# A change to a kernel

A Trainium2 kernel in raw Bass. Each change is traced through the code before it is run; then its result is given, and at the end why.

## The inputs

From the reference program:

~~~python
D_MODEL = 2048
BATCH = 1
SEQ = 256
DEPTH = 1
DEC_BATCH = 1
DEC_SEQ = 64
PAST_LEN = 256
CHUNK = 64
N_HEADS = 8
QK_NOPE = 128
ROPE_DIM = 64
V_DIM = 128
Q_LORA = 512
KV_LORA = 512
ATTN_W = N_HEADS * V_DIM
CONV_CH = D_MODEL - ATTN_W
D_MIX = ATTN_W + CONV_CH
CONV_W = 3
D_IN = Q_LORA + KV_LORA + ROPE_DIM + 3 * CONV_CH
IN_SPLITS = (Q_LORA, Q_LORA + KV_LORA, Q_LORA + KV_LORA + ROPE_DIM,
             Q_LORA + KV_LORA + ROPE_DIM + CONV_CH, Q_LORA + KV_LORA + ROPE_DIM + 2 * CONV_CH)
N_GROUPS = 4
EXPERTS_PER_GROUP = 8
N_EXPERTS = N_GROUPS * EXPERTS_PER_GROUP
TOP_K = 2
D_FF_EXPERT = 512
MOE_BLOCK = 128
QBLK = 128
ROPE_THETA = 10000.0
EPS = 1e-6
ATTN_SCALE = (QK_NOPE + ROPE_DIM) ** -0.5
kernel_name = 'hymba_mla_shortconv_hiermoe_stream_step'
~~~

The reference program's inputs, by name, type and shape:

~~~text
x_prompt: float32 [1, 256, 2048]
x_sample: float32 [1, 64, 2048]
cache_kv_latent: float32 [1, 1, 256, 512]
cache_k_rope: float32 [1, 1, 256, 64]
state_conv: float32 [1, 1, 2, 1024]
norm_mix: float32 [1, 2048]
w_in: float32 [1, 2048, 4160]
norm_q: float32 [1, 512]
w_uq: float32 [1, 512, 1536]
norm_kv: float32 [1, 512]
w_uk: float32 [1, 512, 8, 128]
w_uv: float32 [1, 512, 8, 128]
conv_w: float32 [1, 3, 1024]
norm_attn_out: float32 [1, 1024]
norm_conv_out: float32 [1, 1024]
w_o: float32 [1, 2048, 2048]
norm_ffn: float32 [1, 2048]
w_router_group: float32 [1, 2048, 4]
b_router_group: float32 [1, 4]
w_router_expert: float32 [1, 2048, 4, 8]
b_router_expert: float32 [1, 4, 8]
w_gate: float32 [1, 32, 2048, 512]
w_up: float32 [1, 32, 2048, 512]
w_down: float32 [1, 32, 512, 2048]
norm_final: float32 [2048]
~~~

## The kernel

This version passes the check below. Parts that the changes do not touch are left out, as marked.

~~~python
from contextlib import ExitStack
import concourse.bass as bass
from concourse import mybir
F32 = mybir.dt.float32
F32R = mybir.dt.float32r
I32 = mybir.dt.int32
U32 = mybir.dt.uint32
ALU = mybir.AluOpType
ACT = mybir.ActivationFunctionType
AX = mybir.AxisListType.X
P = 128
D = 2048
SEQ, DEC, PAST = 256, 64, 256
T = SEQ + DEC
TILES = ((0, 128), (128, 128), (256, 64))
# ... lines 16 to 22 left out
KC = D // P
LC = QL // P
KEYS = T + PAST
G, EPG = 4, 8
NE = G * EPG
FF = 512
B = 32
MAXB = -(-T // B)
EPS = 1e-6
SCALE = float(QKD) ** -0.5
SLOTS = 6
SLOT = 4096
RB = 6
SSQ_BANK, ACC_BANK = 6, 7
NEG = -3.0e38
C_ID, C_ROT, C_TRI, C_DUP, C_DROT = 0, 128, 256, 384, 512
C_FOLD, C_THR, C_IOTA, C_COS = 640, 704, 704 + MAXB, 704 + MAXB + P
C_SIN = C_COS + T
C_ALL = C_SIN + T
P_MIX, P_Q, P_KV, P_CONV, P_AO, P_CO, P_ST = 0, 16, 20, 24, 48, 56, 64
P_ALL = 80
# ... lines 44 to 46 left out
def slot_of_item(n):
    return n % SPLIT_SLOTS if n < W_PAIR else n % SLOTS
def projections():
    p = [(f"cq{m}", W_CQ + m // 2, P * (m % 2), P) for m in range(LC)]
    p += [(f"ckv{m}", W_KV + m // 2, P * (m % 2), P) for m in range(LC)]
    p += [("kr", W_KR, 0, ROPE)]
    for j in range(NCH // 2):
        p += [(f"{name}{2 * j + i}", W_CONV + 3 * j + k, P * i, P) for k, name in enumerate("ChB") for i in range(2)]
    return p
# ... lines 56 to 62 stand in the diff
        jobs += [(f"C{2 * j + k}", "act") for k in range(2)]
        jobs += [(f"h{2 * j + k}", "dve") for k in range(2)]
        jobs += [(f"B{2 * j + k}", "dve") for k in range(2)]
        if j == 0:
            jobs += [("okv0", "act"), ("okv1", "act"), ("okv2", "act"), ("okr", "act")]
    jobs += [(f"V{t}_{v}", "act") for t in range(5) for v in range(2)]
    jobs += [("ulast", "act")]
# ... lines 70 to 86 left out
def trunk_layer_kernel(nc: bass.Bass, a):
    jobs = psum_jobs()
    job_index = {name: i for i, (name, _) in enumerate(jobs)}
    drain_count = {}
    for name, engine in jobs:
        drain_count[name] = 1 + sum(1 for n, e in jobs[:job_index[name]] if e == engine)
    splits = projections()
    split_index = {name: u for u, (name, _, _, _) in enumerate(splits)}
    with ExitStack() as ctx:
        def sb(name, shape, dt=F32):
            return ctx.enter_context(nc.sbuf_tensor(name, shape, dt))
        def sem(name):
            return ctx.enter_context(nc.semaphore(name))
# ... lines 100 to 109 left out
        xT_lo = nc.alloc_sbuf_tensor_at("xT_lo", [P, KC, T], F32R, offset=hreg_at)
        xT_hi = nc.alloc_sbuf_tensor_at("xT_hi", [P, KC, T], F32R, offset=hreg_at + 4 * 3 * D)
# ... lines 112 to 115 left out
        const = sb("const", [P, C_ALL])
        par = sb("par", [P, P_ALL])
        ones = sb("ones", [P, P])
        work = sb("work", [P, 5160])
        small = sb("small", [P, 64])
        tables = sb("tables", [1, 3, NE], I32)
        ps = ctx.enter_context(nc.psum_tensor("ps", [P, 8, 512], F32))
# ... lines 123 to 127 left out
        xT_raw = work[:, 3456:4480].rearrange("p (b c t) -> p b c t", b=2, c=4)
# ... lines 129 to 142 left out
        eps_col = small[:, 62:63]
# ... lines 144 to 148 left out
        par_rows = work[0:P_ALL, 1280:1280 + P]
# ... lines 150 to 162 left out
        brow = cq[:, :, :].rearrange("p c t -> p (c t)")[:, 576:612]
# ... lines 164 to 168 left out
        hsum, hsd, hrs = (work[:, w0 + 12 + 3 * k:w0 + 15 + 3 * k] for k in range(3))
        w0 += 24
        lg = work[:, w0:w0 + 24].rearrange("p (i g) -> p i g", i=3)
        le = work[:, w0 + 24:w0 + 120].rearrange("p (i e) -> p i e", i=3)
        m8 = work[:, w0 + 120:w0 + 144].rearrange("p (i e) -> p i e", i=3)
        v8 = work[:, w0 + 144:w0 + 168].rearrange("p (i e) -> p i e", i=3)
        el = work[:, w0 + 168:w0 + 192].rearrange("p (i e) -> p i e", i=3)
# ... lines 176 to 179 left out
        eid = work[:, w0 + 246:w0 + 252].rearrange("p (i k) -> p i k", i=3)
        gate = work[:, w0 + 252:w0 + 258].rearrange("p (i k) -> p i k", i=3)
        dest, rank, high, place, placex = (
            work[:, w0 + 258 + 6 * k:w0 + 264 + 6 * k].rearrange("p (i k) -> p i k", i=3) for k in range(5))
        w0 += 288
        hot = work[:, w0:w0 + 192].rearrange("p (i k e) -> p i k e", i=3, k=2)
        hot2 = work[:, w0 + 192:w0 + 288].rearrange("p (i e) -> p i e", i=3)
        slot_of = work[:, w0 + 288:w0 + 384].rearrange("p (i e) -> p i e", i=3)
        prod_flat = work[:, w0 + 384:w0 + 576]
        prod = work[:, w0 + 384:w0 + 576].rearrange("p (i k e) -> p i k e", i=3, k=2)
        cmp = work[:, w0 + 576:w0 + 576 + NE * (MAXB - 1)].rearrange("p (e j) -> p e j", e=NE)
        w0 += 576 + NE * (MAXB - 1)
        extra, xincl, xexcl = (work[:, w0 + NE * k:w0 + NE * k + NE] for k in range(3))
        w0 += 3 * NE
        i8 = sb("i8", [P, 2, 3, 8], U32)
# ... lines 195 to 202 left out
        xx = mflat[:, 4160:4672].rearrange("p (c j s) -> p c j s", c=4, j=4)
        gTx = mflat[0:B, 4672:4992]
        cqflat = cq[:, :, :].rearrange("p c t -> p (c t)")
        yx = [work[0:B, 0:512], work[0:B, 512:1024], cqflat[0:B, 0:512], cqflat[0:B, 512:1024]]
        eq = work[:, 2560:3328].rearrange("p (i k s) -> p i k s", i=3, k=2)
        pick = work[:, 3328:3712].rearrange("p (i s) -> p i s", i=3)
        pickr = work[:, 3712:4096].rearrange("p (i s) -> p i s", i=3)
        gpick = work[:, 4096:4480].rearrange("p (i s) -> p i s", i=3)
        eqx = work[:, 4480:4672].rearrange("p (i k s) -> p i k s", i=3, k=2)
# ... lines 212 to 218 stand in the diff
        drained = {"act": sem("drained_act"), "dve": sem("drained_dve")}
        s_ones = sem("s_ones")
        xT_hi_ready, xT_lo_ready = sem("xT_hi_ready"), sem("xT_lo_ready")
        w_hi_ready, w_lo_ready = sem("w_hi_ready"), sem("w_lo_ready")
        x_squared, x_rooted, x_scaled = sem("x_squared"), sem("x_rooted"), sem("x_scaled")
        ssq_full, rooted, normed = sem("ssq_full"), sem("rooted"), sem("normed")
        kr_ready, conv_squared, heads_summed = sem("kr_ready"), sem("conv_squared"), sem("heads_summed")
        sq_summed, pool_step = sem("sq_summed"), sem("pool_step")
        ulast_ready = sem("ulast_ready")
        q_ready, max_ready, p_ready = sem("q_ready"), sem("max_ready"), sem("p_ready")
        wo_half_used = sem("wo_half_used")
        s_xagain, s_router, s_gffn, s_gfin = sem("s_xagain"), sem("s_router"), sem("s_gffn"), sem("s_gfin")
        hg_ready, h_squared, logits_full = sem("hg_ready"), sem("h_squared"), sem("logits_full")
        hot_ready, route_in, route_act, route_pe = sem("hot_ready"), sem("route_in"), sem("route_act"), sem("route_pe")
# ... lines 233 to 245 stand in the diff
        s_out, s_stage, s_final = sem("s_out"), sem("s_stage"), sem("s_final")
        xp, xs = a["x_prompt"][0], a["x_sample"][0]
        x_src = (xp[0:128, :], xp[128:256, :], xs)
# ... lines 249 to 253 left out
        def bank(name):
            return ps[:, job_index[name] % RB, :]
        def full(name):
            return job_index[name] + 1
        def claim(pe, name):
            n = job_index[name] - RB
            if n >= 0:
                before, engine = jobs[n]
                pe.wait_ge(drained[engine], drain_count[before])
# ... lines 263 to 269 left out
        def w_raw(u, half):
            _, n, col, width = splits[u]
# ... lines 272 to 311 left out
        def late_loads(sp):
            sp.wait_ge(psum_full, full(f"K{H - 1}_1"))
            for i in range(4):
                v = a["w_router_group"][0].rearrange("(i p c) e -> i p c e", p=P, c=4)
                sp.dma_start(wr[:, 4 * i:4 * i + 4, 0:G], v[i]).then_inc(s_router, 16)
                v = a["w_router_expert"][0].rearrange("(i p c) g e -> i p c (g e)", p=P, c=4)
                sp.dma_start(wr[:, 4 * i:4 * i + 4, G:G + NE], v[i]).then_inc(s_router, 16)
            sp.dma_start(brow[:, 0:G], a["b_router_group"].to_broadcast([P, G])).then_inc(s_router, 16)
            sp.dma_start(brow[:, G:G + NE],
                         a["b_router_expert"].rearrange("a g e -> a (g e)").to_broadcast([P, NE])).then_inc(s_router, 16)
            sp.dma_start(gain, a["norm_ffn"].to_broadcast([P, D])).then_inc(s_gffn, 16)
            sp.wait_ge(psum_full, full(f"PV{H - 1}"))
            sp.wait_ge(s_stage, 64)
            sp.wait_ge(ssq_full, 4)
            for i, (t0, tn) in enumerate(TILES):
                sp.dma_start(xtile[0:tn, i, :], x_src[i]).then_inc(s_xagain, 16)
# ... lines 328 to 333 left out
        def wait_slot_free(sp, last):
            if last in split_index:
                sp.wait_ge(w_lo_ready, 2 * split_index[last] + 2)
            elif last.startswith("half"):
                sp.wait_ge(wo_half_used, int(last[4:]) + 1)
            else:
                sp.wait_ge(psum_full, full(last))
        block = ctx.enter_context(nc.Block())
# ... lines 342 to 350 stand in the diff
                elif n >= SPLIT_SLOTS:
                    sp.wait_ge(psum_full, full(splits[-1][0]))
                for dst, src in parts:
                    sp.dma_start(dst, src).then_inc(slot_full[slot_of_item(n)], 16)
                if n == W_O + 5:
                    late_loads(sp)
            for i in range(SLOTS):
                wait_slot_free(sp, used_by[holder[i]])
                for dst, src in expert_slot(i, a["w_gate"][0, 0], a["w_up"][0, 0], a["w_down"][0, 0]):
                    sp.dma_start(dst, src).then_inc(slot_full[i], 16)
# ... lines 361 to 368 stand in the diff
                        sp.dma_start(dst, src).then_inc(slot_full[i], 16)
            for i, (t0, tn) in enumerate(TILES):
                sp.wait_ge(fin_ready, i + 1)
                out = a["y_prompt"][0][t0:t0 + tn, :] if i < 2 else a["y_sample"][0]
                sp.dma_start(out, xtile[0:tn, i, :]).then_inc(s_final, 16)
            sp.wait_ge(s_final, 48)
            sp.wait_ge(s_out, 64)
# ... lines 376 to 381 stand in the diff
                               a["cache_k_rope"][0, 0].rearrange("(i p) r -> p i r", p=P)).then_inc(s_cache, 16)
            steps = [0]
            for which, (squares, last) in enumerate(((sq_q, "cq3"), (sq_kv, "ckv3"))):
                pool.wait_ge(drained["act"], drain_count[last])
                for m in range(1, LC):
                    ins = pool.tensor_tensor(squares[:, 0, :], squares[:, 0, :], squares[:, m, :], ALU.add)
# ... lines 388 to 397 left out
            def running_sum(acc, count, ready, summed):
                for c in range(count):
                    ready(c)
                    src = sq[:, c % 2, :]
                    if c:
                        pool.wait_ge(summed, c)
                        ins = pool.tensor_tensor(acc, acc, src, ALU.add)
# ... lines 405 to 409 left out
            for s, name in enumerate(("conv_prompt", "conv_sample")):
# ... lines 411 to 416 left out
            pool.dma_start(gain, a["norm_final"].rearrange("(a d) -> a d", a=1).to_broadcast([P, D])).then_inc(s_gfin, 16)
        @block.tensor
        def _(pe):
# ... lines 420 to 430 stand in the diff
                        last = pe.transpose(b[:, c * tn:(c + 1) * tn], xnorm[i][0:tn, f:f + P], ident[0:tn, 0:tn])
                    last.then_inc(psum_full, 1)
            def project(name):
                b = claim(pe, name)
                u = split_index[name]
                width = splits[u][3]
# ... lines 437 to 442 stand in the diff
                    pe.matmul(out, hi, xT_lo[:, c, :], start=False, stop=False)
                    last = pe.matmul(out, lo, xT_hi[:, c, :], start=False, stop=c == KC - 1)
                last.then_inc(psum_full, 1)
# ... lines 446 to 452 stand in the diff
                project(f"ckv{m}")
                if m == 1:
                    pe.wait_ge(s_ones, 2)
                    sum_squares(sq_summed, 1, sq_q[:, 0, :], SSQ_BANK)
            project("kr")
            pe.wait_ge(s_cache, 48)
# ... lines 459 to 468 left out
            for name, col in (("krdup", C_DUP), ("krrot", C_DROT)):
                pe.matmul(claim(pe, name)[:, 0:T], const[0:ROPE, col:col + P], kraw, start=True, stop=True).then_inc(psum_full, 1)
# ... lines 471 to 575 left out
            def output(n):
                b = [claim(pe, f"wo{n}_{i}") for i in range(3)]
                for half in range(2):
# ... lines 579 to 582 left out
                    for j in range(8):
# ... lines 584 to 589 left out
                        first, final = half == 0 and j == 0, half == 1 and j == 7
# ... lines 591 to 609 left out
            def router_logits(n, i):
                tn = TILES[i][1]
                pe.wait_ge(drained["act"], drain_count[f"rt{n}_{i}"])
# ... lines 613 to 632 left out
            tri = const[:, C_TRI:C_TRI + P]
            b = ps[:, SSQ_BANK, :]
            pe.matmul(b[:, 0:32], tri, hot2[:, 0, :], start=True, stop=True)
            pe.matmul(b[:, 32:64], ones[:, :], hot2[:, 0, :], start=True, stop=False)
# ... lines 637 to 643 stand in the diff
            def gather(pk, cols, signal):
                for i, (t0, tn) in enumerate(TILES):
                    for j in range(4):
                        last = pe.matmul(ps[B * j:B * (j + 1), 0, :], pk[0:tn, i, cols],
                                         xn[0:tn, i, 4 * j:4 * j + 4, :].rearrange("t c q -> t (c q)"), start=i == 0, stop=i == 2)
                last.then_inc(signal, 1)
            def gathered_T(signal):
                for c in range(4):
                    last = pe.transpose(ps[:, 1, P * c:P * (c + 1)], gsb[:, P * c:P * (c + 1)], ident)
                last.then_inc(signal, 1)
            def gates_T(src, width, signal):
                for i, (t0, tn) in enumerate(TILES):
                    last = pe.transpose(ps[0:width, 0, t0:t0 + tn], src[0:tn, i, :], ident[0:tn, 0:tn])
                last.then_inc(signal, 1)
            def gate_up(x, s):
                w = ring[:, s, :].rearrange("p (m c n) -> p m c n", m=2, c=4)
                for c in (0, 2):
                    for m in range(2):
                        for o in range(2):
                            r = B * (2 * m + o)
                            last = pe.matmul(ps[r:r + B, 2, :], x[:, c + o, s, :], w[:, m, c + o, :],
                                             start=s == 0 and c == 0, stop=s == 3 and c == 2)
                return last
            def fold(signal):
                for c in range(4):
                    last = pe.matmul(ps[:, 3, 64 * c:64 * c + 64], hsb[:, c, :], const[:, C_FOLD:C_FOLD + 64], start=True, stop=True)
                last.then_inc(signal, 1)
            def down(s):
                w = ring[:, s, :].rearrange("p (c n) -> p c n", c=2)
                for c in range(2):
                    for j in range(4):
                        last = pe.matmul(ps[B * j:B * (j + 1), 4, :], hT[:, 2 * (s - 4) + c, :], w[:, c, 512 * j:512 * j + 512],
                                         start=s == 4 and c == 0, stop=s == 5 and c == 1)
                return last
            def combine(gates, rows, full_sem, free_sem, value):
                for u in range(12):
                    i, n = u // 4, u % 4
                    t0, tn = TILES[i]
                    if u >= 3:
                        pe.wait_ge(free_sem, value(u - 2))
                    pe.matmul(ps[0:tn, 5 + u % 3, :], gates[:, t0:t0 + tn], rows[n], start=True, stop=True).then_inc(full_sem, 1)
            def extra_blocks(q, comb_before, e):
                count = pe.value_load(tables[0:1, 1, bass.ds(e, 1)], min_val=1, max_val=MAXB)
                with pe.If(count > 1):
                    before = pe.value_load(tables[0:1, 0, bass.ds(e, 1)], min_val=0, max_val=64)
                    with pe.Fori(1, count) as k:
                        x = before + k
                        pe.wait_ge(x_pick, x)
                        pe.wait_ge(gt_copied, q + 1)
                        gather(pickrx, slice(0, B), x_gathered)
# ... lines 694 to 717 stand in the diff
            gathered_T(transposed)
            pe.wait_ge(routed, 3)
            with pe.Fori(0, NE // 4) as q:
                comb_before = q * 12 + 1
                for b in range(4):
                    e = q * 4 + b
                    pe.wait_ge(xg_ready, e + 1)
                    for s in range(4):
                        pe.wait_ge(slot_full[s], e * 32 + expert_count(s))
                        gate_up(xg, s).then_inc(weights_used, 1)
                    if b == 3:
                        pe.wait_ge(pick_ready, q + 2)
                    cols = slice(B * ((b + 1) % 4), B * ((b + 1) % 4) + B)
                    if b == 1:
                        pe.wait_ge(gt_copied, q + 1)
                    gather(pickr, cols, gathered)
                    pe.wait_ge(h_copied, e + 1)
                    fold(folded)
# ... lines 736 to 741 stand in the diff
                        pe.wait_ge(slot_full[s], e * 32 + expert_count(s))
                        if s == 4 and b:
                            pe.wait_ge(y_copied, e)
                        down(s).then_inc(weights_used, 1)
# ... lines 746 to 748 left out
                drained_extra = pe.value_load(tables[0:1, 2, bass.ds(q * 4 + 3, 1)], min_val=12, max_val=12 * 64)
                pe.wait_ge(x_added, drained_extra)
                combine(gT, [yg[:, 512 * n:512 * n + 512] for n in range(4)], comb_full, comb_added, lambda v: q * 12 + (v + 1))
        @block.scalar
        def _(act):
# ... lines 754 to 767 stand in the diff
                act.wait_ge(x_squared, i + 1)
                act.activation(xsd[0:tn, i:i + 1], xss[0:tn, i:i + 1], ACT.Sqrt, bias=eps_col[0:tn, :], scale=1.0 / D).then_inc(x_rooted, 1)
            act.wait_ge(psum_full, full("par"))
            drain("par", act.copy(par[:, :], bank("par")[:, 0:P_ALL]))
            def split_hi(u):
                if u >= len(splits):
                    return
                _, n, _, width = splits[u]
                act.wait_ge(slot_full[slot_of_item(n)], slot_count(n))
                if u >= 2:
# ... lines 778 to 789 stand in the diff
                for m in range(LC):
                    split_hi(split_index[f"{name}{m}"] + 2)
                    if name == "ckv" and m == 3:
                        act.wait_ge(ssq_full, 1)
                        root_of("q", ps[:, SSQ_BANK, 0:T], QL)
                    act.wait_ge(psum_full, full(f"{name}{m}"))
                    act.copy(dst[:, m, 0:T], bank(f"{name}{m}")[:, 0:T])
                    drain("", act.activation(sqd[:, m, :], bank(f"{name}{m}")[:, 0:T], ACT.Square))
# ... lines 798 to 801 left out
            drain("kr", act.copy(kraw, bank("kr")[0:ROPE, 0:T]))
            for i in range(2):
                act.wait_ge(psum_full, full(f"cc{i}"))
                drain("cc", act.copy(ckv[:, :, T + P * i:T + P * (i + 1)], bank(f"cc{i}").rearrange("p (c k) -> p c k", c=LC)))
            act.wait_ge(psum_full, full("ckr"))
            drain("ckr", act.copy(krt[:, T:T + 256], bank("ckr")[:, 0:256]))
            def conv_square(c):
                act.wait_ge(drained["dve"], drain_count[f"B{c}"])
# ... lines 810 to 812 left out
            for j in range(NCH // 2):
                for i in range(2):
# ... lines 815 to 818 left out
                    drain("C", act.copy(csb[:, i, :], bank(f"C{2 * j + i}")[:, 0:T]))
# ... lines 820 to 910 left out
            act.activation(hsd, hsum, ACT.Sqrt, bias=eps_col[:, :], scale=1.0 / D).then_inc(route_act, 1)
# ... lines 912 to 915 left out
            def copy_gathered(src_full, value, signal):
                act.wait_ge(src_full, value)
                act.copy(gsb, ps[:, 0, :]).then_inc(signal, 1)
            def copy_xT(dst, src_full, value, signal):
                act.wait_ge(src_full, value)
                act.copy(dst.rearrange("p c j s -> p (c j s)"), ps[:, 1, :]).then_inc(signal, 1)
            def copy_gate_up(signal):
                act.copy(hsb.rearrange("p c q -> p q c"), ps[:, 2, :].rearrange("p (q c) -> p q c", c=4)).then_inc(signal, 1)
            def silu(signal):
                act.activation(sil, ps[:, 3, 0:256].rearrange("p (c m s) -> p c m s", c=4, m=2)[:, :, 0, :], ACT.Silu).then_inc(signal, 1)
            def copy_result(rows, signal):
                for j in range(4):
                    last = act.copy(rows[j], ps[B * j:B * (j + 1), 4, :])
                last.then_inc(signal, 1)
            def extra_blocks(e):
                count = act.value_load(tables[0:1, 1, bass.ds(e, 1)], min_val=1, max_val=MAXB)
                with act.If(count > 1):
                    before = act.value_load(tables[0:1, 0, bass.ds(e, 1)], min_val=0, max_val=64)
                    with act.Fori(1, count) as k:
                        x = before + k
                        copy_gathered(x_gathered, x, x_copied)
                        copy_xT(xx, x_transposed, x, x_ready)
# ... lines 938 to 948 stand in the diff
            act.wait_ge(routed, 3)
            with act.Fori(0, NE // 4) as q:
                for b in range(4):
# ... lines 952 to 958 left out
                    if b == 0:
                        act.wait_ge(gt_full, q + 1)
                        act.wait_ge(comb_added, q * 12 + 1)
                        act.copy(gT, ps[:, 0, 0:T]).then_inc(gt_copied, 1)
# ... lines 963 to 967 left out
            for i, (t0, tn) in enumerate(TILES):
                act.wait_ge(comb_added, 12 * (NE // 4 - 1) + 4 * (i + 1) + 1)
                act.activation(r2[0:tn, D * i:D * (i + 1)], xtile[0:tn, i, :], ACT.Square, accum_out=xss[0:tn, i:i + 1]).then_inc(fin_squared, 1)
                act.wait_ge(fin_squared, i + 1)
                act.activation(xsd[0:tn, i:i + 1], xss[0:tn, i:i + 1], ACT.Sqrt, bias=eps_col[0:tn, :], scale=1.0 / D).then_inc(fin_rooted, 1)
        @block.vector
        def _(dve):
            step = [0]
            def link(ins):
                step[0] += 1
                ins.then_inc(dve_step, 1)
                dve.wait_ge(dve_step, step[0])
            def drain(name, ins):
                ins.then_inc(drained["dve"], 1)
            dve.memset(ones[:, :], 1.0).then_inc(s_ones, 1)
            dve.memset(eps_col, EPS).then_inc(s_ones, 1)
            def scale_x(i):
                tn = TILES[i][1]
# ... lines 986 to 1008 stand in the diff
                width = splits[u][3]
                for half in range(2):
                    dve.wait_ge(w_hi_ready, 2 * u + half + 1)
                    f = slice(8 * half, 8 * half + 8)
                    dve.tensor_tensor(w_lo[:, u % 2, f, 0:width], w_raw(u, half), w_hi[:, u % 2, f, 0:width].bitcast(F32),
                                      ALU.subtract).then_inc(w_lo_ready, 1)
            scale_x(0)
# ... lines 1016 to 1025 stand in the diff
                dve.wait_ge(rooted, which)
                link(dve.reciprocal(rs, rs))
                for m, dst in enumerate(chunks):
                    dve.scalar_tensor_tensor(dst, dst, par[:, gains + m:gains + m + 1], rs, ALU.mult, ALU.mult).then_inc(normed, 1)
            def rotate(out, plain, swapped, a_, b_, name):
                if name == "krrot":
                    dve.wait_ge(psum_full, full("krdup"))
                    drain("krdup", dve.tensor_tensor(a_, plain, cos, ALU.mult))
# ... lines 1034 to 1036 left out
                drain(name, dve.tensor_tensor(b_, swapped, sin, ALU.mult))
# ... lines 1038 to 1042 left out
            rotate(krt[:, 0:T], bank("krdup")[:, 0:T], bank("krrot")[:, 0:T], rot_a, rot_b, "krrot").then_inc(kr_ready, 1)
# ... lines 1044 to 1064 left out
                drain("B", dve.tensor_tensor(mix[:, 8 + c, SEQ:T], b[:, SEQ:T], cv[:, SEQ + 2:UE - 2], ALU.mult))
# ... lines 1066 to 1132 left out
            for n in range(4):
                f = slice(512 * n, 512 * n + 512)
                for i, (t0, tn) in enumerate(TILES):
# ... lines 1136 to 1138 left out
                    if i < 2:
                        drain(name, dve.tensor_tensor(h, b, h, ALU.add))
                    else:
                        link(dve.tensor_tensor(h, b[0:64, :], h, ALU.add))
                        drain(name, dve.tensor_tensor(h, b[64:128, :], h, ALU.add))
                    dve.wait_ge(drained["dve"], drain_count[name])
                    dve.tensor_tensor(xn[0:tn, i, 4 * n:4 * n + 4, :].rearrange("t c q -> t q c"),
                                      h.rearrange("t (q c) -> t q c", c=4), gain[0:tn, f].rearrange("t (q c) -> t q c", c=4),
                                      ALU.mult).then_inc(hg_ready, 1)
            dve.wait_ge(h_squared, 12)
            dve.tensor_reduce(hsum, hss, AX, ALU.add).then_inc(route_in, 1)
            dve.wait_ge(route_act, 1)
            link(dve.reciprocal(hrs, hsd))
            link(dve.memset(lg, NEG))
            dve.wait_ge(logits_full, 12)
# ... lines 1154 to 1164 stand in the diff
            link(dve.tensor_tensor(ghot, iota[:, 0:G].unsqueeze(1).to_broadcast([P, 3, G]),
                                   gidx.unsqueeze(2).to_broadcast([P, 3, G]), ALU.is_equal))
            gsel = prod_flat[:, 0:96].rearrange("p (i g e) -> p i g e", i=3, g=G)
            link(dve.tensor_tensor(gsel, le.rearrange("p i (g e) -> p i g e", g=G),
# ... lines 1169 to 1176 stand in the diff
            link(dve.tensor_tensor(hot, iota.unsqueeze(1).unsqueeze(1).to_broadcast([P, 3, 2, NE]),
                                   eid.unsqueeze(3).to_broadcast([P, 3, 2, NE]), ALU.is_equal))
            dve.tensor_tensor(hot2, hot[:, :, 0, :], hot[:, :, 1, :], ALU.add).then_inc(hot_ready, 1)
            dve.wait_ge(route_act, 2)
            link(dve.tensor_reduce(gsum, gx, AX, ALU.add))
            link(dve.reciprocal(gp, gsum))
            dve.wait_ge(route_act, 3)
            link(dve.tensor_scalar(den, ev, 1.0, None, ALU.add))
            link(dve.reciprocal(rden, den))
            link(dve.tensor_tensor(gate[:, :, 0], gp, rden, ALU.mult))
# ... lines 1187 to 1216 stand in the diff
                    tn = TILES[i][1]
                    dve.wait_ge(full_sem, value(u + 1))
                    h = xtile[0:tn, i, 512 * n:512 * n + 512]
                    dve.tensor_tensor(h, ps[0:tn, 5 + u % 3, :], h, ALU.add).then_inc(signal, 1)
# ... lines 1221 to 1227 stand in the diff
                    before = dve.value_load(tables[0:1, 0, bass.ds(e, 1)], min_val=0, max_val=64)
                    with dve.Fori(1, count) as k:
                        x = before + k
                        done = [0]
                        def link_x(ins):
                            done[0] += 1
# ... lines 1234 to 1249 stand in the diff
                def link_q(ins):
                    done[0] += 1
                    ins.then_inc(blk_step, 1)
                    dve.wait_ge(blk_step, q * links + done[0])
                for b in range(4):
                    e = q * 4 + b
                    link_q(dve.tensor_copy(dest, placex))
                    link_q(dve.tensor_scalar(placex, placex, -512.0, None, ALU.add))
                    if b == 3:
# ... lines 1259 to 1265 stand in the diff
                assert done[0] == links, done
                add_results(comb_full, lambda v: q * 12 + v, comb_added)
            dve.wait_ge(s_gfin, 16)
            for i, (t0, tn) in enumerate(TILES):
                dve.wait_ge(fin_rooted, i + 1)
                link(dve.reciprocal(xrs[0:tn, i:i + 1], xsd[0:tn, i:i + 1]))
                dve.scalar_tensor_tensor(xtile[0:tn, i, :], xtile[0:tn, i, :], xrs[0:tn, i:i + 1], gain[0:tn, :],
                                         ALU.mult, ALU.mult).then_inc(fin_ready, 1)
# ... lines 1274 to 1319 left out
~~~

## The check

Each version is built for the chip and then run in the instruction-level simulator with its race detector on. The run must end, and the outputs must be finite and agree with the reference within bounds. A version can fail by a data race, a semaphore race, a deadlock, NaN or inf, wrong values, a read of memory that it has not written, or a refusal by the build. The simulator fills memory that was never written with NaN and refuses most reads of bytes that still belong to an earlier tile.

## Change 1, to the kernel above

~~~diff
--- before.py
+++ after.py
@@ -56,7 +56,7 @@
 KT = ((0, 128), (128, 128), (256, 128), (384, 128), (512, 64))
 def psum_jobs():
     jobs = [("par", "act")]
-    jobs += [(f"xt{i}_{k}", "dve") for i in range(3) for k in range(4)]
+    jobs += [(f"xt{i}_{k}", "dve") for k in range(4) for i in range(3)]
     jobs += [(f"cq{m}", "act") for m in range(LC)] + [(f"ckv{m}", "act") for m in range(LC)]
     jobs += [("kr", "act"), ("cc0", "act"), ("cc1", "act"), ("ckr", "act"), ("krdup", "dve"), ("krrot", "dve")]
     for j in range(NCH // 2):
@@ -212,7 +212,7 @@
         pickx = work[:, 4672:4768].rearrange("p (i s) -> p i s", i=3)
         pickrx = work[:, 4768:4864].rearrange("p (i s) -> p i s", i=3)
         gpickx = work[:, 4864:4960].rearrange("p (i s) -> p i s", i=3)
-        s_const, s_par, s_cache = sem("s_const"), sem("s_par"), sem("s_cache")
+        s_const, s_par, s_par_pool, s_cache = sem("s_const"), sem("s_par"), sem("s_par_pool"), sem("s_cache")
         s_x = [sem(f"s_x{i}") for i in range(3)]
         slot_full = [sem(f"slot_full{i}") for i in range(SLOTS)]
         psum_full = sem("psum_full")
@@ -233,13 +233,14 @@
         routed = sem("routed")
         dve_step = sem("dve_step")
         conv_summed = sem("conv_summed")
+        gates_ready, x_gates = sem("gates_ready"), sem("x_gates")
         pick_ready, gathered, g_copied, transposed = sem("pick_ready"), sem("gathered"), sem("g_copied"), sem("transposed")
         xg_ready, weights_used, h_copied, folded = sem("xg_ready"), sem("weights_used"), sem("h_copied"), sem("folded")
         silu_ready, hT_ready, y_copied = sem("silu_ready"), sem("hT_ready"), sem("y_copied")
         gt_full, gt_copied, comb_full, comb_added = sem("gt_full"), sem("gt_copied"), sem("comb_full"), sem("comb_added")
         x_pick, x_gathered, x_copied, x_transposed = sem("x_pick"), sem("x_gathered"), sem("x_copied"), sem("x_transposed")
-        x_ready, x_gu, x_hcopied, x_folded = sem("x_ready"), sem("x_gu"), sem("x_hcopied"), sem("x_folded")
-        x_silu, x_hT, x_ycopied, extra_done = sem("x_silu"), sem("x_hT"), sem("x_ycopied"), sem("extra_done")
+        x_ready, x_hcopied, x_folded = sem("x_ready"), sem("x_hcopied"), sem("x_folded")
+        x_silu, x_hT, x_ycopied, extra_used = sem("x_silu"), sem("x_hT"), sem("x_ycopied"), sem("extra_used")
         x_gtfull, x_gtcopied, x_full, x_added = sem("x_gtfull"), sem("x_gtcopied"), sem("x_full"), sem("x_added")
         blk_step, x_step = sem("blk_step"), sem("x_step")
         fin_squared, fin_rooted, fin_ready = sem("fin_squared"), sem("fin_rooted"), sem("fin_ready")
@@ -342,9 +343,9 @@
         @block.sync
         def _(sp):
             sp.dma_start(xtile[:, 0, :], x_src[0]).then_inc(s_x[0], 16)
-            sp.dma_start(const[:, :], a["const"]).then_inc(s_const, 16)
             sp.dma_start(xtile[:, 1, :], x_src[1]).then_inc(s_x[1], 16)
             sp.dma_start(xtile[0:64, 2, :], x_src[2]).then_inc(s_x[2], 16)
+            sp.dma_start(const[:, :], a["const"]).then_inc(s_const, 16)
             for n, parts, _ in w1:
                 if item_before[n] is not None:
                     wait_slot_free(sp, used_by[item_before[n]])
@@ -361,8 +362,8 @@
             sp.wait_ge(routed, 3)
             with sp.Fori(1, NE) as e:
                 before = sp.value_load(tables[0:1, 0, bass.ds(e, 1)], min_val=0, max_val=64)
-                sp.wait_ge(extra_done, before + 1)
                 for i in range(SLOTS):
+                    sp.wait_ge(extra_used, before * SLOTS + (i + 1))
                     sp.wait_ge(weights_used, e * SLOTS + (i + 1 - SLOTS))
                     w = [a[k][0, bass.ds(e, 1)].rearrange("a b c -> (a b) c") for k in ("w_gate", "w_up", "w_down")]
                     for dst, src in expert_slot(i, *w):
@@ -376,6 +377,11 @@
             sp.wait_ge(s_stage, 64)
         @block.gpsimd
         def _(pool):
+            pool.dma_start(par_rows[P_CO:P_CO + 8, :], a["norm_conv_out"].rearrange("a (c p) -> (a c) p", p=P)).then_inc(s_par_pool, 16)
+            pool.dma_start(par_rows[P_CONV:P_CONV + 24, :],
+                           a["conv_w"][0].rearrange("j (c p) -> (j c) p", p=P)).then_inc(s_par_pool, 16)
+            pool.dma_start(par_rows[P_ST:P_ST + 16, :],
+                           a["state_conv"][0, 0].rearrange("j (c p) -> (j c) p", p=P)).then_inc(s_par_pool, 16)
             pool.dma_start(cstage, a["cache_kv_latent"][0, 0].rearrange("(i p) l -> p i l", p=P)).then_inc(s_cache, 16)
             for k in range(2):
                 pool.dma_start(ckrstage[:, :, ROPE * k:ROPE * (k + 1)],
@@ -420,11 +426,13 @@
             def wait_weights(n):
                 pe.wait_ge(slot_full[slot_of_item(n)], slot_count(n))
             pe.wait_ge(s_const, 16)
-            pe.wait_ge(s_par, 16 * 7)
+            pe.wait_ge(s_par, 16 * 4)
+            pe.wait_ge(s_par_pool, 16 * 3)
             pe.transpose(claim(pe, "par")[:, 0:P_ALL], par_rows, ident[0:P_ALL, 0:P_ALL]).then_inc(psum_full, 1)
-            for i, (t0, tn) in enumerate(TILES):
-                pe.wait_ge(x_scaled, i + 1)
-                for k in range(4):
+            for k in range(4):
+                for i, (t0, tn) in enumerate(TILES):
+                    if k == 0:
+                        pe.wait_ge(x_scaled, i + 1)
                     b = claim(pe, f"xt{i}_{k}")
                     for c in range(4):
                         f = P * (4 * k + c)
@@ -437,6 +445,8 @@
                 for c in range(KC):
                     if c % 8 == 0:
                         pe.wait_ge(w_lo_ready, 2 * u + 1 + c // 8)
+                    if u == 0 and c % 4 == 0:
+                        pe.wait_ge(xT_lo_ready, 3 * (c // 4) + 3)
                     hi, lo = w_hi[:, u % 2, c, 0:width], w_lo[:, u % 2, c, 0:width]
                     out = b[0:width, 0:T]
                     pe.matmul(out, hi, xT_hi[:, c, :], start=c == 0, stop=False)
@@ -446,7 +456,6 @@
             def sum_squares(summed, count, src, bank):
                 pe.wait_ge(summed, count)
                 pe.matmul(ps[:, bank, 0:T], ones[:, :], src, start=True, stop=True).then_inc(ssq_full, 1)
-            pe.wait_ge(xT_lo_ready, 12)
             for m in range(LC):
                 project(f"cq{m}")
             for m in range(LC):
@@ -637,7 +646,7 @@
             pe.matmul(b[:, 32:64], tri, hot2[:, 1, :], start=False, stop=True)
             pe.matmul(b[0:64, 64:96], ones[:, 0:64], hot2[:, 0, :], start=True, stop=False)
             pe.matmul(b[0:64, 64:96], ones[:, 0:64], hot2[:, 1, :], start=False, stop=False)
-            pe.matmul(b[0:64, 64:96], tri[0:64, 0:64], hot2[0:64, 2, :], start=False, stop=True)
+            pe.matmul(b[0:64, 64:96], tri[0:64, 0:64], hot2[0:64, 2, :], start=False, stop=True).then_inc(route_pe, 1)
             for i, (t0, tn) in enumerate(TILES):
                 last = pe.matmul(b[:, 96:128], ones[0:tn, :], hot2[0:tn, i, :], start=i == 0, stop=i == 2)
             last.then_inc(route_pe, 1)
@@ -694,24 +703,23 @@
                         pe.wait_ge(x_copied, x)
                         pe.wait_ge(xg_ready, e + 2)
                         gathered_T(x_transposed)
+                        pe.wait_ge(x_gates, x)
                         gates_T(gpickx, B, x_gtfull)
                         pe.wait_ge(x_ready, x)
                         for s in range(4):
-                            last = gate_up(xx, s)
-                        last.then_inc(x_gu, 1)
+                            gate_up(xx, s).then_inc(extra_used, 1)
                         pe.wait_ge(x_hcopied, x)
                         fold(x_folded)
                         pe.wait_ge(x_hT, x)
                         pe.wait_ge(y_copied, e + 1)
                         for s in (4, 5):
-                            last = down(s)
-                        last.then_inc(extra_done, 1)
+                            down(s).then_inc(extra_used, 1)
                         pe.wait_ge(x_ycopied, x)
                         pe.wait_ge(x_gtcopied, x)
                         pe.wait_ge(comb_added, comb_before)
                         pe.wait_ge(x_added, x * 12)
                         combine(gTx, yx, x_full, x_added, lambda v: x * 12 + v)
-            pe.sem_inc(extra_done, 1)
+            pe.sem_inc(extra_used, SLOTS)
             pe.wait_ge(pick_ready, 1)
             gather(pickr, slice(0, B), gathered)
             pe.wait_ge(g_copied, 1)
@@ -736,6 +744,7 @@
                     pe.wait_ge(g_copied, e + 2)
                     gathered_T(transposed)
                     if b == 0:
+                        pe.wait_ge(gates_ready, q + 1)
                         gates_T(gpick, P, gt_full)
                     pe.wait_ge(hT_ready, e + 1)
                     for s in (4, 5):
@@ -754,14 +763,11 @@
             def drain(name, ins):
                 ins.then_inc(drained["act"], 1)
             loads = ((P_MIX, a["norm_mix"], 16), (P_Q, a["norm_q"], 4), (P_KV, a["norm_kv"], 4),
-                     (P_AO, a["norm_attn_out"], 8), (P_CO, a["norm_conv_out"], 8))
+                     (P_AO, a["norm_attn_out"], 8))
             for first, src, n in loads:
                 act.dma_start(par_rows[first:first + n, :], src.rearrange("a (c p) -> (a c) p", p=P)).then_inc(s_par, 16)
-            act.dma_start(par_rows[P_CONV:P_CONV + 24, :],
-                           a["conv_w"][0].rearrange("j (c p) -> (j c) p", p=P)).then_inc(s_par, 16)
-            act.dma_start(par_rows[P_ST:P_ST + 16, :],
-                           a["state_conv"][0, 0].rearrange("j (c p) -> (j c) p", p=P)).then_inc(s_par, 16)
             act.wait_ge(s_ones, 2)
+            act.activation(small[:, 63:64], eps_col, ACT.Sqrt)
             for i, (t0, tn) in enumerate(TILES):
                 act.wait_ge(s_x[i], 16)
                 act.activation(xnorm[i][0:tn, :], xtile[0:tn, i, :], ACT.Square, accum_out=xss[0:tn, i:i + 1]).then_inc(x_squared, 1)
@@ -778,12 +784,12 @@
                     act.wait_ge(psum_full, full(splits[u - 2][0]))
                 for half in range(2):
                     act.copy(w_hi[:, u % 2, 8 * half:8 * half + 8, 0:width], w_raw(u, half)).then_inc(w_hi_ready, 1)
-            for i, (t0, tn) in enumerate(TILES):
-                for k in range(4):
+            for k in range(4):
+                for i, (t0, tn) in enumerate(TILES):
                     act.wait_ge(drained["dve"], drain_count[f"xt{i}_{k}"])
-                    act.copy(xT_hi[:, 4 * k:4 * k + 4, t0:t0 + tn], xT_raw[:, k % 2, :, 0:tn]).then_inc(xT_hi_ready, 1)
-                if i:
-                    split_hi(i - 1)
+                    act.copy(xT_hi[:, 4 * k:4 * k + 4, t0:t0 + tn], xT_raw[:, (3 * k + i) % 2, :, 0:tn]).then_inc(xT_hi_ready, 1)
+                if k in (1, 3):
+                    split_hi(k // 2)
             def root_of(which, src, width):
                 act.activation(rs, src, ACT.Sqrt, bias=eps_col[:, :], scale=1.0 / width).then_inc(rooted, 1)
             def latent(name, dst, sqd):
@@ -938,11 +944,11 @@
                         act.wait_ge(x_gtfull, x)
                         act.wait_ge(x_added, x * 12)
                         act.copy(gTx, ps[0:B, 0, 0:T]).then_inc(x_gtcopied, 1)
-                        act.wait_ge(x_gu, x)
+                        act.wait_ge(extra_used, x * SLOTS + 4)
                         copy_gate_up(x_hcopied)
                         act.wait_ge(x_folded, x)
                         silu(x_silu)
-                        act.wait_ge(extra_done, x + 1)
+                        act.wait_ge(extra_used, x * SLOTS + 6)
                         copy_result(yx, x_ycopied)
             copy_gathered(gathered, 1, g_copied)
             copy_xT(xg, transposed, 1, xg_ready)
@@ -986,23 +992,24 @@
                 dve.wait_ge(x_rooted, i + 1)
                 link(dve.reciprocal(xrs[0:tn, i:i + 1], xsd[0:tn, i:i + 1]))
                 dve.tensor_scalar(xnorm[i][0:tn, :], xtile[0:tn, i, :], xrs[0:tn, i:i + 1], None, ALU.mult).then_inc(x_scaled, 1)
-            def xT_low(i, k):
+            def xT_low(v):
+                k, i = v // 3, v % 3
                 t0, tn = TILES[i]
-                dve.wait_ge(xT_hi_ready, 4 * i + k + 1)
-                dve.tensor_tensor(xT_lo[:, 4 * k:4 * k + 4, t0:t0 + tn], xT_raw[:, k % 2, :, 0:tn],
+                dve.wait_ge(xT_hi_ready, v + 1)
+                dve.tensor_tensor(xT_lo[:, 4 * k:4 * k + 4, t0:t0 + tn], xT_raw[:, v % 2, :, 0:tn],
                                   xT_hi[:, 4 * k:4 * k + 4, t0:t0 + tn].bitcast(F32), ALU.subtract).then_inc(xT_lo_ready, 1)
-            def xT_tile(i):
-                t0, tn = TILES[i]
-                for k in range(4):
-                    if i or k >= 2:
-                        dve.wait_ge(xT_lo_ready, 4 * i + k - 1)
+            def xT_jobs(first, end):
+                for v in range(first, end):
+                    k, i = v // 3, v % 3
+                    tn = TILES[i][1]
+                    if v >= 2:
+                        dve.wait_ge(xT_lo_ready, v - 1)
                     dve.wait_ge(psum_full, full(f"xt{i}_{k}"))
                     drain("xt", dve.tensor_tensor(
-                        xT_raw[:, k % 2, :, 0:tn], bank(f"xt{i}_{k}")[:, 0:4 * tn].rearrange("p (c t) -> p c t", c=4),
+                        xT_raw[:, v % 2, :, 0:tn], bank(f"xt{i}_{k}")[:, 0:4 * tn].rearrange("p (c t) -> p c t", c=4),
                         par[:, P_MIX + 4 * k:P_MIX + 4 * k + 4].unsqueeze(2).to_broadcast([P, 4, tn]), ALU.mult))
-                    if k:
-                        xT_low(i, k - 1)
-                xT_low(i, 3)
+                    if v:
+                        xT_low(v - 1)
             def split_lo(u):
                 if u >= len(splits):
                     return
@@ -1016,10 +1023,10 @@
             scale_x(1)
             scale_x(2)
             dve.wait_ge(drained["act"], drain_count["par"])
-            xT_tile(0)
-            xT_tile(1)
+            xT_jobs(0, 6)
             split_lo(0)
-            xT_tile(2)
+            xT_jobs(6, 12)
+            xT_low(11)
             for u in range(1, split_index["kr"] + 1):
                 split_lo(u)
             def scale_chunks(which, chunks, gains):
@@ -1154,11 +1161,15 @@
             for i, (t0, tn) in enumerate(TILES):
                 b = ps[0:tn, ACC_BANK, 36 * i:36 * i + 36]
                 for dst, c0, cn in ((lg, 0, G), (le, G, NE)):
-                    link(dve.scalar_tensor_tensor(dst[0:tn, i, 0:cn], b[:, c0:c0 + cn], hrs[0:tn, i:i + 1],
-                                                  brow[0:tn, c0:c0 + cn], ALU.mult, ALU.add))
+                    last = dve.scalar_tensor_tensor(dst[0:tn, i, 0:cn], b[:, c0:c0 + cn], hrs[0:tn, i:i + 1],
+                                                    brow[0:tn, c0:c0 + cn], ALU.mult, ALU.add)
+            link(last)
             for i in range(3):
-                link(dve.max(m8[:, i, :], lg[:, i, :]))
-                link(dve.max_index(i8[:, 0, i, :], m8[:, i, :], lg[:, i, :]))
+                last = dve.max(m8[:, i, :], lg[:, i, :])
+            link(last)
+            for i in range(3):
+                last = dve.max_index(i8[:, 0, i, :], m8[:, i, :], lg[:, i, :])
+            link(last)
             dve.tensor_tensor(gx, lg[:, :, 0:G], m8[:, :, 0:1].to_broadcast([P, 3, G]), ALU.subtract).then_inc(route_in, 1)
             link(dve.tensor_copy(gidx, i8[:, 0, :, 0]))
             iota = const[:, C_IOTA:C_IOTA + NE]
@@ -1169,8 +1180,11 @@
                                    ghot.unsqueeze(3).to_broadcast([P, 3, G, EPG]), ALU.mult))
             link(dve.tensor_reduce(el, gsel.rearrange("p i g e -> p i e g"), AX, ALU.add))
             for i in range(3):
-                link(dve.max(v8[:, i, :], el[:, i, :]))
-                link(dve.max_index(i8[:, 1, i, :], v8[:, i, :], el[:, i, :]))
+                last = dve.max(v8[:, i, :], el[:, i, :])
+            link(last)
+            for i in range(3):
+                last = dve.max_index(i8[:, 1, i, :], v8[:, i, :], el[:, i, :])
+            link(last)
             dve.tensor_tensor(dv, v8[:, :, 1], v8[:, :, 0], ALU.subtract).then_inc(route_in, 1)
             link(dve.tensor_copy(eidx, i8[:, 1, :, 0:2]))
             link(dve.scalar_tensor_tensor(eid, gidx.unsqueeze(2).to_broadcast([P, 3, 2]), float(EPG), eidx, ALU.mult, ALU.add))
@@ -1187,30 +1201,20 @@
             link(dve.tensor_tensor(gate[:, :, 1], gate[:, :, 0], ev, ALU.mult))
             dve.wait_ge(route_pe, 1)
             b = ps[:, SSQ_BANK, :]
-            link(dve.tensor_tensor(cmp, b[:, 96:128].unsqueeze(2).to_broadcast([P, NE, MAXB - 1]),
-                                   const[:, C_THR:C_THR + MAXB - 1].unsqueeze(1).to_broadcast([P, NE, MAXB - 1]), ALU.is_gt))
-            link(dve.tensor_reduce(extra, cmp, AX, ALU.add))
-            link(dve.tensor_tensor_scan(xincl, extra, extra, 0.0, ALU.add, ALU.bypass))
-            link(dve.tensor_tensor(xexcl, xincl, extra, ALU.subtract))
-            dve.tensor_copy(tables[0:1, 0, :], xexcl[0:1, :]).then_inc(routed, 1)
-            dve.tensor_scalar(tables[0:1, 1, :], extra[0:1, :], 1.0, None, ALU.add).then_inc(routed, 1)
-            dve.tensor_scalar(tables[0:1, 2, :], xincl[0:1, :], 12.0, 12.0, ALU.mult, ALU.add).then_inc(routed, 1)
-            link(dve.tensor_copy(slot_of[:, 0:2, :], b[:, 0:64].rearrange("p (i e) -> p i e", i=2)))
+            dve.tensor_copy(slot_of[:, 0:2, :], b[:, 0:64].rearrange("p (i e) -> p i e", i=2))
             link(dve.tensor_copy(slot_of[0:64, 2, :], b[0:64, 64:96]))
-            for k in range(2):
-                link(dve.tensor_tensor(prod[:, :, k, :], hot[:, :, k, :], slot_of, ALU.mult))
+            link(dve.tensor_tensor(prod, hot, slot_of.unsqueeze(2).to_broadcast([P, 3, 2, NE]), ALU.mult))
             link(dve.tensor_reduce(rank, prod, AX, ALU.add))
+            dve.scalar_tensor_tensor(place, eid, float(B), rank, ALU.mult, ALU.add)
             link(dve.tensor_scalar(high, rank, float(B), -1.0e6, ALU.is_ge, ALU.mult))
-            link(dve.scalar_tensor_tensor(place, eid, float(B), rank, ALU.mult, ALU.add))
             link(dve.tensor_tensor(place, place, high, ALU.add))
-            link(dve.scalar_tensor_tensor(placex, eid, 512.0, rank, ALU.mult, ALU.add))
-            def pick_tokens(link, where, width, eq, pick, pickr, gpick, signal):
+            def pick_tokens(link, where, width, eq, pick, pickr, gpick, signal, gates_signal):
                 link(dve.tensor_tensor(eq, const[:, C_IOTA:C_IOTA + width].unsqueeze(1).unsqueeze(1).to_broadcast([P, 3, 2, width]),
                                        where.unsqueeze(3).to_broadcast([P, 3, 2, width]), ALU.is_equal))
                 link(dve.tensor_tensor(pick, eq[:, :, 0, :], eq[:, :, 1, :], ALU.add))
+                dve.tensor_tensor(pickr, pick, hrs.unsqueeze(2).to_broadcast([P, 3, width]), ALU.mult).then_inc(signal, 1)
                 link(dve.tensor_tensor(eq, eq, gate.unsqueeze(3).to_broadcast([P, 3, 2, width]), ALU.mult))
-                link(dve.tensor_tensor(gpick, eq[:, :, 0, :], eq[:, :, 1, :], ALU.add))
-                dve.tensor_tensor(pickr, pick, hrs.unsqueeze(2).to_broadcast([P, 3, width]), ALU.mult).then_inc(signal, 1)
+                dve.tensor_tensor(gpick, eq[:, :, 0, :], eq[:, :, 1, :], ALU.add).then_inc(gates_signal, 1)
             def add_results(full_sem, value, signal):
                 for u in range(12):
                     i, n = u // 4, u % 4
@@ -1221,7 +1225,7 @@
             def times_up(signal):
                 dve.tensor_tensor(hT, sil, ps[:, 3, 0:256].rearrange("p (c m s) -> p c m s", c=4, m=2)[:, :, 1, :],
                                   ALU.mult).then_inc(signal, 1)
-            x_links = 5
+            x_links = 4
             def extra_blocks(e):
                 count = dve.value_load(tables[0:1, 1, bass.ds(e, 1)], min_val=1, max_val=MAXB)
                 with dve.If(count > 1):
@@ -1234,16 +1238,27 @@
                             ins.then_inc(x_step, 1)
                             dve.wait_ge(x_step, x * x_links + done[0])
                         link_x(dve.tensor_scalar(dest, dest, float(-B), None, ALU.add))
-                        pick_tokens(link_x, dest, B, eqx, pickx, pickrx, gpickx, x_pick)
+                        pick_tokens(link_x, dest, B, eqx, pickx, pickrx, gpickx, x_pick, x_gates)
                         assert done[0] == x_links
                         dve.wait_ge(x_silu, x)
                         times_up(x_hT)
                         add_results(x_full, lambda v: before * 12 + (k * 12 + v - 12), x_added)
-            pick_tokens(link, place, P, eq, pick, pickr, gpick, pick_ready)
+            pick_tokens(link, place, P, eq, pick, pickr, gpick, pick_ready, gates_ready)
+            dve.wait_ge(route_pe, 2)
+            b = ps[:, SSQ_BANK, :]
+            link(dve.tensor_tensor(cmp, b[:, 96:128].unsqueeze(2).to_broadcast([P, NE, MAXB - 1]),
+                                   const[:, C_THR:C_THR + MAXB - 1].unsqueeze(1).to_broadcast([P, NE, MAXB - 1]), ALU.is_gt))
+            link(dve.tensor_reduce(extra, cmp, AX, ALU.add))
+            link(dve.tensor_tensor_scan(xincl, extra, extra, 0.0, ALU.add, ALU.bypass))
+            link(dve.tensor_tensor(xexcl, xincl, extra, ALU.subtract))
+            dve.tensor_copy(tables[0:1, 0, :], xexcl[0:1, :]).then_inc(routed, 1)
+            dve.tensor_scalar(tables[0:1, 1, :], extra[0:1, :], 1.0, None, ALU.add).then_inc(routed, 1)
+            dve.tensor_scalar(tables[0:1, 2, :], xincl[0:1, :], 12.0, 12.0, ALU.mult, ALU.add).then_inc(routed, 1)
+            link(dve.scalar_tensor_tensor(placex, eid, 512.0, rank, ALU.mult, ALU.add))
             dve.sem_inc(comb_added, 1)
             dve.sem_inc(x_added, 12)
             dve.sem_inc(x_step, x_links)
-            links = 13
+            links = 12
             dve.wait_ge(routed, 3)
             with dve.Fori(0, NE // 4) as q:
                 done = [0]
@@ -1259,7 +1274,7 @@
                         dve.wait_ge(gathered, q * 4 + 4)
                         dve.wait_ge(gt_full, q + 1)
                         link_q(dve.tensor_scalar(place, place, float(-P), None, ALU.add))
-                        pick_tokens(link_q, place, P, eq, pick, pickr, gpick, pick_ready)
+                        pick_tokens(link_q, place, P, eq, pick, pickr, gpick, pick_ready, gates_ready)
                     dve.wait_ge(silu_ready, e + 1)
                     times_up(hT_ready)
                     extra_blocks(e)
~~~

### Trace

1. The hunks in order.
- `psum_jobs`: xt jobs ordered k-major, v = 3k+i, job index v+1, bank (v+1) % 6.
- New semaphores `s_par_pool`, `gates_ready`, `x_gates`, `extra_used`; `x_gu` and `extra_done` go.
- SP: the `const` load moves after x; the expert reload waits on `extra_used` per slot.
- Pool: takes three `par_rows` loads on `s_par_pool`.
- PE: split par waits, k-major transposes, `xT_lo_ready` waits inside `project`, a second `route_pe` increment, `extra_used` increments, `x_gates` and `gates_ready` waits.
- ACT: four par loads, a Sqrt into `small[:, 63:64]`, k-major `xT_hi` copies, `extra_used` waits.
- DVE: `xT_jobs`, batched links in the router, `route_pe` stages, reordered `pick_tokens`, `x_links` 4, `links` 12.

2. Par loads. ACT issues 4 DMAs, giving 64 = `16 * 4`. Pool issues 3 on its own semaphore, giving 48. Both waits are full totals. Rows 0-24 and 48-56 come from ACT, rows 24-48, 56-64 and 64-80 from Pool, so all 80 rows are covered without overlap. The dummy Sqrt reads `eps_col` after `act.wait_ge(s_ones, 2)` and writes column 63, next to `eps_col` at 62. Other users of column 63 would be in lines left out.

3. The xT pipeline. `full` of job v is v+2. DVE drain count is v+1, met by the `xT_raw` write of v. ACT copy v waits for it and raises `xT_hi_ready` to v+1, the value `xT_low(v)` waits for. All three use buffer v % 2. Is buffer v % 2 overwritten early? For v=2 the wait `xT_lo_ready >= 1` is low(0), for v=11 it is 10, low(9). Low(v-2) had itself waited on ACT's copy, so both readers are done. PE claims: v=5 (index 6) waits on the par drain, v=6 on DVE's drain of v=0.

4. Is there a cycle around `split_lo(0)`? It follows the write of v=5 and needs `w_hi_ready` 1 and 2. ACT runs `split_hi(0)` after copy 5, which needs drain 6, already issued. Low(5) comes after the write of v=6, which needs low(4), issued in the first call. `split_hi(1)` follows copy 11. In `project` with u=0, c=0, 4, 8, 12 wait for 3, 6, 9, 12 lows, which is all three tiles of k = c//4. `cq0` has index 13 and claims on job 7, v=6, a DVE drain that needs nothing from `project`. The chain runs through.

5. Router batching. The six `scalar_tensor_tensor` writes hit disjoint parts of `lg` and `le`, after the linked memset, and `link(last)` precedes `max`. The three `max` calls write disjoint `m8[:, i, :]`, then one link, then `max_index`. The Trainium skill, "DVE: scalar operands, raw-bit mode, write accounting and state across instructions", calls the DVE queue one in-order queue. The passing code also signals `rotate` and `drained` counts cumulatively, and here the last instruction's increment stands between every writer and reader. The unlinked `slot_of[:, 0:2, :]` copy is covered by the next link, and the unlinked `place` write by the link on `high` before `place + high`. The broadcast `slot_of.unsqueeze(2)` has shape [P, 3, 2, NE], matching `prod` and `hot`.

6. `pick_tokens` has three links now. Extra blocks: 1 + 3 = 4 = `x_links`. Main loop: 4 × 2 + 1 + 3 = 12 = `links`. Inside, `pickr` reads the linked `pick`; `eq*gate` follows the link on `pick`, the last earlier reader of `eq`. The final `gpick` reads `eq` unlinked, but a link (`place` or `dest` update) comes before the next write of `eq`. `gates_ready` is 1 before the loop and q+2 after b=3, so PE's wait of q+1 at b=0 is met. The overwrite of `gpick` follows `dve.wait_ge(gt_full, q + 1)`. `x_gates` starts at 0 like `x_pick` and reaches x in block x. `placex` is written under a link before the loop.

7. `extra_used`. It starts at 6 from `pe.sem_inc`, and block x (from 1) adds one per slot, so slot s gives 6x+s+1. ACT waits on 6x+4 after s=3 and 6x+6 after s=5, the old `x_gu` and `extra_done` points. SP at expert e waits on 6·before+i+1. With before=0 that is 1..6, met by the initial 6. With before=2 it is 13..18, slot i of block 2, the last extra block before e. Matmuls finish in program order, so each value names one instruction.

8. `route_pe`. Other increments and waits: the old code had one printed increment and DVE waited for 1. Now value 1 comes from the last matmul into `b[0:64, 64:96]`, and value 2 from the loop into `b[:, 96:128]`. No wait stands on PE between them:
`for i, (t0, tn) in enumerate(TILES): last = pe.matmul(b[:, 96:128], ...)`.

9. DVE after `dve.wait_ge(route_pe, 1)` runs at once
`dve.tensor_copy(slot_of[:, 0:2, :], b[:, 0:64]...)` and `dve.tensor_copy(slot_of[0:64, 2, :], b[0:64, 64:96])`.
`b` is `ps[:, SSQ_BANK, :]`, bank 6, on both engines. Is DVE's read of bank 6 ordered against PE's three writes to columns 96:128? PE's writes span all 128 partitions, so all four quadrants. DVE's first copy also spans 128 partitions. The wait for `route_pe >= 2` comes only after `pick_tokens`, far later. Do the waits just before help? `route_act` 2 and 3 come from ACT on `route_in` signals and have no path from these matmuls. PE does not wait on DVE's copies either. Nothing orders the two sides.

10. The columns are disjoint, so the bytes read are final: `start=True` at i=0 clears written-bits, not data. The Trainium skill, "PSUM — Partial Sum Buffer", states that two engines on one bank and quadrant collide even at disjoint columns, with an error and wrong reads, and that guards go by bank, not by address. The old single increment after the last matmul gave that guard; the new first increment removes it for these two copies.

11. Remaining places. `cmp` reads `b[:, 96:128]` after `route_pe >= 2`, which is ordered. PE's first `gather` writes bank 0 and `gathered_T` bank 1, away from bank 6. `combine` uses banks 5-7 only after `routed >= 3`, which follows the linked `cmp`. The net semaphore count grows by two.

12. Weighing. The counts and pipelines of steps 2-7 close on printed lines, with no cycle found. The pair in step 9 is unordered on every schedule: a PE write and a DVE read of PSUM bank 6 in the same quadrants. Whether they overlap in time depends on how late DVE reaches its wait, but no semaphore separates them. If the check tracked only bytes the version would pass, since the columns differ. The forecast is a PSUM bank conflict reported as a data race at the `slot_of` copy.

Verdict before the run: it fails with a data race (chance of passing: 27 in 100).

### Result

The version failed with a data race.

~~~text
PsumBankConflict: PSUM bank conflict (core 0): DVE READ(ps) and the earlier PE WRITE(ps) both use PSUM bank 6, partitions 0-31, and nothing orders them: the earlier instruction is PE instruction #2277 and engine DVE is only synchronized with PE instructions through #2275.
Prior Instruction I-2983 :  PE Matmult out=[dt.float32@ps_set+3168:[[4096, 128], [1, 32]]] in=[dt.float32@work_set+1560:[[5160, 128], [1, 32]], dt.float32@ones_set:[[128, 128], [1, 128]]] start_tensor_calc=False stop_tensor_calc=False tile_size=(128, 128) tile_position=(0, 0) 
Current Instruction I-5741 : DVE TensorCopy wait:S[route_pe]>=1 out=[dt.float32@work_set+1624:[[5160, 128], [1, 64]]] in=[dt.float32@ps_set+3072:[[4096, 128], [1, 64]]] 
~~~

## Trying a fix

Steps 8 to 10 found it: the reported DVE copy waits for `route_pe` >= 1 (PE #2275), while PE #2277 still writes bank 6 columns 96:128. Moving those counts to `ACC_BANK` keeps the early signal; `hot_ready` already follows DVE's reads there.

~~~diff
--- before.py
+++ after.py
@@ -649,5 +649,5 @@
             pe.matmul(b[0:64, 64:96], tri[0:64, 0:64], hot2[0:64, 2, :], start=False, stop=True).then_inc(route_pe, 1)
             for i, (t0, tn) in enumerate(TILES):
-                last = pe.matmul(b[:, 96:128], ones[0:tn, :], hot2[0:tn, i, :], start=i == 0, stop=i == 2)
+                last = pe.matmul(ps[:, ACC_BANK, 96:128], ones[0:tn, :], hot2[0:tn, i, :], start=i == 0, stop=i == 2)
             last.then_inc(route_pe, 1)
             def gather(pk, cols, signal):
@@ -1246,5 +1246,5 @@
             pick_tokens(link, place, P, eq, pick, pickr, gpick, pick_ready, gates_ready)
             dve.wait_ge(route_pe, 2)
-            b = ps[:, SSQ_BANK, :]
+            b = ps[:, ACC_BANK, :]
             link(dve.tensor_tensor(cmp, b[:, 96:128].unsqueeze(2).to_broadcast([P, NE, MAXB - 1]),
                                    const[:, C_THR:C_THR + MAXB - 1].unsqueeze(1).to_broadcast([P, NE, MAXB - 1]), ALU.is_gt))
~~~

The early copies read bank 6, whose last writer is counted by `route_pe` 1; the counts go to bank 7 and `cmp` reads them after value 2. `combine` reuses bank 7 only after `routed` 3, behind `cmp`. No count changes. The left-out PE wait for `hot_ready` is likely present, since the matmuls read `hot2`. The main risk is a later fault in the reordered picks or extra blocks that the first stop hid. Chance of passing: 82 in 100.

The patched version passed the check.

The run confirms that the bank conflict is gone and that no other fault shows in this check; the patched version was not run on a chip. The patch cures the fault: the counts move to bank 7, no order is added, and the early `route_pe` signal stays. PE's wait for `hot_ready` stands in left-out lines, as the forecast says with "likely". A wait for `route_pe` >= 2 before the `slot_of` copies would also order them, but it would take back the early start.

## Why change 1 failed

The rule that decides the case is in the Trainium skill, "PSUM — Partial Sum Buffer": two engines on one bank and quadrant collide even at disjoint columns.

In the original kernel the single increment stood after the last of the matmuls into `b[:, 96:128]` and ordered the `slot_of` copies behind all of them.

A chip would be harmed whenever the two accesses overlap in time: the same page reports an error status and wrong reads (not run).

The trace in hindsight. The forecast was right, by the real cause. Step 9 decided it: it paired the `slot_of` copy after `dve.wait_ge(route_pe, 1)` with the matmuls into `b[:, 96:128]` in bank 6, and step 10 supplied the bank rule. The result settles the doubt of step 12: the check tracks the bank and not only bytes. Step 2 left the other users of column 63 to left-out lines, and step 9's claim about `route_act` rested on ACT lines that are left out; the message confirms that no such path ordered DVE behind the later matmuls. The patched version leaves the code of steps 2 to 7 as it was.

To carry over. When a semaphore increment is added earlier in a run of matmuls so that a PSUM reader can start sooner, check which bank and quadrants the remaining matmuls write. Disjoint columns of the same bank and quadrant do not separate them from the reader.
